# A change to a kernel

A Trainium2 kernel in Tile. Each change is traced through the code before it is run; then its result is given, and at the end why.

## The inputs

From the reference program:

~~~python
D_MODEL = 1024
BATCH = 1
SEQ = 512
DEPTH = 2
GRID_W = 64
ROPE_THETA = 10000.0
EPS = 1e-6
Q_BLOCK = 128
MLA_HEADS = 8
MLA_Q_LORA = 256
MLA_KV_LORA = 128
MLA_NOPE = 64
MLA_ROPE = 32
MLA_V = 64
MLA_QK = MLA_NOPE + MLA_ROPE
GQA_HEADS = 8
GQA_KV_HEADS = 2
GQA_HEAD_DIM = 64
POOL_WINDOWS = (2, 4, 8, 16)
POOL_GROUPS = 4
POOL_GROUP = 128
POOL_WIDTH = POOL_GROUPS * POOL_GROUP
N_BRANCH = 3
MLA_OUT = MLA_HEADS * MLA_V
GQA_OUT = GQA_HEADS * GQA_HEAD_DIM
D_FF = 2816
CONV_W = 3
IN_SIZES = (MLA_Q_LORA, MLA_KV_LORA, MLA_ROPE,
            GQA_HEADS * GQA_HEAD_DIM, GQA_KV_HEADS * GQA_HEAD_DIM, GQA_KV_HEADS * GQA_HEAD_DIM,
            POOL_WIDTH, N_BRANCH * D_MODEL)
IN_WIDTH = (MLA_Q_LORA + MLA_KV_LORA + MLA_ROPE
            + (GQA_HEADS + 2 * GQA_KV_HEADS) * GQA_HEAD_DIM
            + POOL_WIDTH + N_BRANCH * D_MODEL)
kernel_name = 'hybrid_mla_gqa_pool_convffn_encoder'
_drawn_inputs = setup_inputs
def setup_inputs(seed: int = 0) -> dict:
    key = jax.random.key(seed)
    ks = jax.random.split(key, 24)
    f32 = jnp.float32
    def dense(k, shape, fan_in):
        return jax.random.normal(k, shape, f32) * (fan_in ** -0.5)
    def gain(k, shape):
        return 1.0 + 0.1 * jax.random.normal(k, shape, f32)
    L = DEPTH
    conv_center = jnp.zeros((CONV_W, 1), f32).at[CONV_W // 2].set(1.0)
    return {
        'x': jax.random.normal(ks[0], (BATCH, SEQ, D_MODEL), f32),
        'attn_norm_g': gain(ks[1], (L, D_MODEL)),
        'w_in': dense(ks[2], (L, D_MODEL, IN_WIDTH), D_MODEL),
        'mla_q_norm_g': gain(ks[3], (L, MLA_Q_LORA)),
        'mla_w_uq': dense(ks[4], (L, MLA_Q_LORA, MLA_HEADS * MLA_QK), MLA_Q_LORA),
        'mla_kv_norm_g': gain(ks[5], (L, MLA_KV_LORA)),
        'mla_w_ukv': dense(ks[6], (L, MLA_KV_LORA, MLA_HEADS * (MLA_NOPE + MLA_V)), MLA_KV_LORA),
        'mla_q_head_g': gain(ks[7], (L, MLA_QK)),
        'mla_k_head_g': gain(ks[8], (L, MLA_QK)),
        'gqa_q_head_g': gain(ks[9], (L, GQA_HEAD_DIM)),
        'gqa_k_head_g': gain(ks[10], (L, GQA_HEAD_DIM)),
        'pool_w': dense(ks[11], (L, POOL_GROUPS, POOL_GROUP, POOL_GROUP), POOL_GROUP),
        'pool_scale': gain(ks[12], (L, POOL_WIDTH)),
        'w_branch_mla': dense(ks[13], (L, MLA_OUT, D_MODEL), MLA_OUT),
        'w_branch_gqa': dense(ks[14], (L, GQA_OUT, D_MODEL), GQA_OUT),
        'w_branch_pool': dense(ks[15], (L, POOL_WIDTH, D_MODEL), POOL_WIDTH),
        'w_out': dense(ks[16], (L, D_MODEL, D_MODEL), D_MODEL),
        'ffn_norm_g': gain(ks[17], (L, D_MODEL)),
        'ffn_w_up': dense(ks[18], (L, D_MODEL, 2 * D_FF), D_MODEL),
        'ffn_conv_w': conv_center[None] + 0.3 * jax.random.normal(ks[19], (L, CONV_W, 2 * D_FF), f32),
        'ffn_conv_b': 0.01 * jax.random.normal(ks[20], (L, 2 * D_FF), f32),
        'ffn_w_down': dense(ks[21], (L, D_FF, D_MODEL), D_FF),
    }
def setup_inputs(seed=0):
    import zlib
    import numpy as np
    out = dict(_drawn_inputs(seed))
    spreads = {}
    factors = {'mla_q_norm_g': 7.654,
     'mla_kv_norm_g': 4.207,
     'mla_q_head_g': 6.963,
     'mla_k_head_g': 6.554,
     'gqa_q_head_g': 8.0,
     'gqa_k_head_g': 8.0,
     'ffn_conv_b': 5.543}
    for name, (base, spread) in spreads.items():
        noise = np.random.default_rng([zlib.crc32(name.encode()), seed]).standard_normal(out[name].shape)
        drawn = base * np.exp(spread * noise) if base else spread * noise
        out[name] = __import__('jax').numpy.asarray(drawn.astype(out[name].dtype))
    for name, factor in factors.items():
        out[name] = (out[name] * factor).astype(out[name].dtype)
    return out
~~~

## The kernel

This version passes the check below. Parts that the changes do not touch are left out, as marked.

~~~python
import heapq
from contextlib import ExitStack
import numpy as np
import concourse.bass as bass
import concourse.tile as tile
from concourse import mybir
from concourse._compat import with_exitstack
F32 = mybir.dt.float32
F32R = mybir.dt.float32r
I32 = mybir.dt.int32
AF = mybir.ActivationFunctionType
ALU = mybir.AluOpType
AX = mybir.AxisListType
PSUM = bass.MemoryType.PSUM
P = 128
T = 512
D = 1024
KC = D // P
# ... lines 19 to 21 left out
D_FF = 2816
FC = D_FF // P
WINDOWS = (2, 4, 8, 16)
SLOT = 512
NSLOT = 47
WIDE = 528
NWIDE = 5
RAW = 3
EXTRA = (("q", 2, (2, 5)), ("n", 2, (6, 7)), ("v", 1, (1, 3)))
SOONER = {1: 3 * KC, 0: 6 * KC}
LAG = {2: 1, 1: 4, 0: 8}
PRO = 0.47
PRE_A = 16
PRE_B = 8
# ... lines 36 to 41 stand in the diff
PLAN = {"gqa": (-4.2, -1.0, -0.2, 0.0, 0.65, 2.411, 4.57, 32.003)}
LEAD = {"mla": (1.2, 14)}
D_OUT, D_IN, D_LAT = 3.2, 4.0, 6.0
D_FREE, D_SUM = 0.8, 2.0
REST = 0.4
W_BIAS = 2.54
C_BIAS = 0.0
PRM_AG, PRM_FG, PRM_PS, PRM_CQ, PRM_CKV = 0, 8, 16, 20, 22
PRM_W0 = 23
PRM_W1 = PRM_W0 + 2 * FC
PRM_W2 = PRM_W1 + 2 * FC
PRM_B = PRM_W2 + 2 * FC
PRM_MQ = PRM_B + 2 * FC
# ... lines 55 to 57 left out
def _order(br):
    r, lag = [], LAG[br]
    for m in range(KC + lag):
        r += [(k, pos.index(m)) for k, b, pos in EXTRA if b == br and m in pos]
        if m < KC:
# ... lines 63 to 67 left out
UNITS = {"g": KC, "b": 4, "q": 4, "n": 2, "v": 2}
def _widths():
    r = [384] * KC + [T] * 8 + [T] * KC + [288] * 4 + [T] + [288] * 4
    for br in (2, 1, 0):
        late = []
        for k, _ in _order(br):
            if k in "nv":
                late = WIDTHS[k]
            else:
                r += WIDTHS[k][:1] + late + WIDTHS[k][1:]
                late = []
    return r + [T] * (2 * KC) + [T] * (4 * FC) + [T] * (2 * FC)
def _seven():
# ... lines 81 to 87 stand in the diff
    for wd in _widths() * L:
        if len(slots) <= KC or slots[-1] + wd > 1024:
            slots.append(0)
        pieces.append((len(slots) - 1, slots[-1], wd))
        slots[-1] += wd
    return pieces, slots
class Filler:
    def __init__(self, gen, total):
        self.gen, self.total, self.done = gen, total, 0
    def step(self):
        if self.done < self.total:
# ... lines 99 to 105 left out
    def finish(self):
        self.upto(self.total)
        for _ in self.gen:
            raise AssertionError("more units than said")
class Clock:
    SEM = 0.15
    def __init__(self):
        self.now, self.n, self.heap, self.busy = 0.0, 0, [], False
        self.fin, self.free, self.ready = 0.0, {}, {}
# ... lines 115 to 123 left out
    def took(self, engine, cost, lock=None):
        start = self.now + (0.0 if self.source is None else 0.13 if self.source == engine else self.SEM)
        start = max(start, self.free.get(engine, 0.0))
        self.free[engine] = start + cost
# ... lines 128 to 133 left out
        self.fin = max(self.fin, self.free[engine])
    def pop(self):
        t, _, fn = heapq.heappop(self.heap)
        keep, self.now = self.now, t
        busy, self.busy = self.busy, True
        self.fin = t
# ... lines 140 to 148 left out
    def done(self, *key):
        self.ready[key] = self.fin + self.SEM
    def need(self, *keys):
        for k in keys:
            while k not in self.ready:
                self.pop()
            self.to(self.ready[k])
    def has(self, *keys):
        return all(self.ready.get(k, 1e9) <= self.now for k in keys)
    def chain(self, *steps, after=0.2):
        def go(n, source=None, since=None):
            if n == len(steps):
                return
            keys, fn = steps[n] if isinstance(steps[n], tuple) else ((), steps[n])
            late = [self.ready.get(k, self.now + 0.5) for k in keys]
            if late and max(late) > self.now:
                self.at(max(late) - self.now, lambda: go(n))
                return
            eng, most = self.gives_way.get(fn, (None, 0.0))
            since = self.now if since is None else since
            if self.free.get(eng, 0.0) > self.now + 0.02 and self.now < since + most:
                self.at(self.free[eng] - self.now, lambda: go(n, source, since))
                return
            self.fin, self.source, self.last = self.now, source, None
            fn()
            source, self.source = self.last, None
            self.at(max(0.0, self.fin - self.now), lambda: go(n + 1, source))
        self.at(after, lambda: go(0))
# ... lines 177 to 182 left out
        self.ck, self.eng, self.kind, self.table = ck, eng, kind, 0
# ... lines 184 to 194 left out
    def activation(self, out, in_, func, **k):
        t = self.TABLE.get(func)
        if t and t != self.table and not (t == 2 and func is AF.Tanh and self.table == 3):
            self.table = t
            self.ck.took(self.kind, 1.28)
        self._count(out, 0.00082, (0.08 if in_.space is PSUM else 0.107) + 0.1 * sum(not isinstance(v, float) for v in k.values()))
        return self.eng.activation(out, in_, func, **k)
# ... lines 202 to 204 left out
    def tensor_tensor(self, out, *a):
        self._two(out, *a, ins=a[:2])
        return self.eng.tensor_tensor(out, *a)
# ... lines 208 to 231 left out
def trunk(ctx: ExitStack, tc: tile.TileContext, x, w, prm, gb, cst, pad, out):
    nc = tc.nc
    ctx.enter_context(tc.manual_schedule())
    ck = Clock()
    at, need, done, chain, low = ck.at, ck.need, ck.done, ck.chain, ck.low
    V, A, G = Engine(ck, nc.vector, "DVE"), Engine(ck, nc.scalar, "ACT"), Engine(ck, nc.gpsimd, "Pool")
    PE, SY = nc.tensor, nc.sync
    cp = ctx.enter_context(tc.tile_pool(name="cp", bufs=1))
    rawp = ctx.enter_context(tc.tile_pool(name="rawp", bufs=RAW))
    hlp = ctx.enter_context(tc.tile_pool(name="hlp", bufs=LA + 3))
# ... lines 242 to 247 left out
    def slot(name, dt=F32):
        uid[0] += 1
        t = sp.tile([P, SLOT], dt, tag="s", name=f"{name}_{uid[0]}")
        return t
    def wide(name):
        uid[0] += 1
        return wp.tile([P, WIDE], F32, tag="w", name=f"{name}_{uid[0]}")
    def small(name, shape, dt=F32, bufs=2):
        uid[0] += 1
        t = sm.tile(shape, dt, tag=name, name=f"{name}_{uid[0]}", bufs=bufs)
        return t
    nbank = {"acc": 2, "S": 1, "ST": 2, "AV": 2, "mi": 1}
    banks = {k: [0.0] * n for k, n in nbank.items()}
    def ps(tag):
        while not banks[tag]:
            ck.pop()
        ck.to(heapq.heappop(banks[tag]))
        uid[0] += 1
        t = pp.tile([P, T], F32, tag=tag, name=f"ps_{tag}_{uid[0]}", bufs=nbank[tag])
        return t
# ... lines 268 to 272 left out
    def free(tag):
        heapq.heappush(banks[tag], ck.fin + ck.SEM)
# ... lines 275 to 278 left out
    st = {"dma": 0, "split": 0, "use": 0}
    raws, halves, pool_only = {}, {}, [False]
    seven, sums = _seven(), []
    def w_dma():
        i = st["dma"]
        t = slot("raw") if i < KC else rawp.tile([P, 1024], F32, tag="raw", name=f"raw{i}")
        SY.dma_start(t[:, :swidth[i]], w[int(soff[i]):int(soff[i + 1])].rearrange("(p c) -> p c", p=P))
        raws[i] = t
        st["dma"] += 1
    def w_split():
        j = st["split"]
        sl, off, wd = pieces[j]
        while st["dma"] <= sl:
# ... lines 292 to 294 left out
        lo = hlp.tile([P, T], F32R, tag="wl", name=f"wl{j}")
        ck.fin = ck.now
        if j == 0:
            V.tensor_copy(hi[:, :wd], r)
        else:
            A.activation(hi[:, :wd], r, AF.Copy)
        e = V if j < KC else G if j < KC + 3 or pool_only[0] else pick(W_BIAS, ck.fin + ck.SEM)
        ck.free[e.kind] = max(ck.free.get(e.kind, 0.0), ck.fin + ck.SEM)
        e.tensor_tensor(lo[:, :wd], r, f(hi[:, :wd]), ALU.subtract)
        done("w", j)
        if j + 1 == len(pieces) or pieces[j + 1][0] > sl:
            at(max(0.0, ck.free[e.kind] - ck.now) + D_FREE, lambda: w_upto(sl + 1 + RAW))
        halves[j] = (hi, lo)
        st["split"] += 1
    def w_seven():
        j = st["split"]
        sl, off, wd = pieces[j]
        while st["dma"] <= sl:
            w_dma()
# ... lines 314 to 344 stand in the diff
        t = max(t, ck.now)
        dve, pool = (max(t, ck.free.get(e, 0.0)) for e in ("DVE", "Pool"))
        return V if dve + 0.61 + bias < pool + 1.18 else G
    def w_upto(n):
        while st["dma"] < min(len(swidth), n):
            w_dma()
    def w_ahead(j):
        while st["split"] <= min(j, len(pieces) - 1):
            (w_seven if seven[st["split"]] else w_split)()
    def wnext():
        j = st["use"]
        n, held = j, 1 + seven[j]
        while j > LA and n + 1 < len(pieces) and held + 1 + seven[n + 1] <= (LA + 3 if any(seven[j:n + 2]) else LA + 1):
            n += 1
# ... lines 359 to 365 stand in the diff
        ck.to(ck.now + rhs.shape[-1] / 2400.0 + 0.0135)
    def turn(o, src):
        PE.transpose(o, src, ident)
        ck.to(ck.now + 0.108)
    def mm3(o, lh, ll, rh, rl, start, stop):
        mm(o, lh, rh, start, False)
        mm(o, lh, rl, False, False)
        mm(o, ll, rh, False, stop)
    XM = cp.tile([P, KC, T], F32, tag="XM", name="XM")
    HH = cp.tile([P, KC, T], F32R, tag="HH", name="HH")
    HL = cp.tile([P, KC, T], F32R, tag="HL", name="HL")
    unit = cp.tile([P, P], F32R, tag="unit", name="unit")
    C = cp.tile([P, NCST], F32, tag="C", name="C")
    xsp = dp.tile([KC, P, T], F32, tag="xsp", name="xsp")
# ... lines 380 to 386 left out
    def split(hi, lo, src, scale=None, eng=None):
        steps = []
        if scale is None:
            steps.append(lambda: A.activation(hi, src, AF.Copy))
            steps.append(lambda: (eng or V).tensor_tensor(lo, src, f(hi), ALU.subtract))
        else:
            steps.append(lambda: A.activation(hi, src, AF.Copy, scale=scale))
            steps.append(lambda: V.scalar_tensor_tensor(lo, src, scale, f(hi), ALU.mult, ALU.subtract))
        return steps
    def norm_steps(gen, kc, g, sq):
# ... lines 397 to 399 left out
        def hi():
            A.activation(hh, xk, AF.Copy, scale=g)
            if sq is not None:
                A.activation(t[:, :T], xk, AF.Square)
        def lo():
            V.scalar_tensor_tensor(hl, xk, g, f(hh), ALU.mult, ALU.subtract)
            done("H", gen, kc)
        def add():
            if kc > 0:
                G.tensor_tensor(sq[:, :T], sq[:, :T], t[:, :T], ALU.add)
            done("sq", gen, kc)
        return [hi, lo, add]
# ... lines 412 to 435 left out
    def norm_begin(gen, sq):
        part = small("prt", [P, 16])
        parts[gen] = part
        chain(([("sq", gen, kc) for kc in range(KC)], lambda: V.tensor_reduce(
            part, sq[:, :T].rearrange("p (j r) -> p j r", r=32), AX.X, ALU.add, apply_transpose=True)),
              lambda: done("prt", gen), after=0.0)
    def norm_finish(gen, out, force=False):
        if gen not in parts or not (force or ck.ready.get(("prt", gen), 1e9) + D_SUM <= ck.now):
            return
        need(("prt", gen))
        s2 = ps("S")
        mm(s2[:, :16], C[:, C_GRP:C_GRP + P], parts.pop(gen), True, True)
        a, a4 = small("fac", [P, 16]), small("fac4", [P, 16])
        rt, rbc = out["rt"], out["rbc"] = small("rt", [P, 4]), slot("rbc")
        def mean():
            V.tensor_scalar(a, s2[:, :16], 1.0 / D, EPS, ALU.mult, ALU.add)
            free("S")
        def tokens():
            V.tensor_tensor(a4, a, C[:, C_SEL:C_SEL + 16], ALU.mult)
            V.tensor_reduce(rt, a4.rearrange("p (b g) -> p b g", g=4), AX.X, ALU.add)
            done("rt", gen)
        def rows():
            V.transpose(rbc[:, :T].rearrange("p (j r) -> p j r", r=32), bc(a.unsqueeze(2), [P, 16, 32]))
            done("rbc", gen)
        chain(mean, lambda: G.tensor_tensor(a, a, bc(mhalf, [P, 16]), ALU.pow), tokens, rows, after=0.3)
    def copy(out, in_, psum=True, bias=C_BIAS):
# ... lines 462 to 468 left out
        else:
            A.activation(out, in_, AF.Copy)
    parts = {}
    def bc(ap, shape):
        return ap.to_broadcast(shape)
    def rope_steps(dst, src, cs, sn, shape, half, eng2, eng=None):
        hold = []
        def parts():
            t2 = slot("rp2")
# ... lines 478 to 481 left out
            t2v = t2[:, :n].rearrange(lead, **dict(zip("ba" if len(shape) == 4 else "b", (shape[-1], shape[-2]))))
            hold.append(t2v)
            one, two = (Ellipsis, slice(0, half)), (Ellipsis, slice(half, 2 * half))
# ... lines 485 to 488 left out
        def add():
            if dst is src:
                V.tensor_tensor(dst, src, cs, ALU.mult)
            (eng or eng2).tensor_tensor(dst, dst, hold[0], ALU.add)
        return [parts, add]
    def layer(l, sq, xsrc):
        pr = prms[l]
        G1, G2 = 2 * l, 2 * l + 1
        MQ, MK = [[cp.tile([P, 4, 4, 96], F32, tag=f"{n}{g}", name=f"{n}{g}") for g in range(2)] for n in ("MQ", "MK")]
# ... lines 498 to 504 left out
        def tables():
# ... lines 506 to 510 left out
            for tb, o in zip(tabs, (0, 128)):
                for i, c0 in ((0, C_CG), (1, C_SG)):
                    G.tensor_tensor(
                        tb[:, 256 * i:256 * i + 256].rearrange("p (b f) -> p b f", b=4),
                        C[:, c0:c0 + 256].rearrange("p (b f) -> p b f", b=4),
                        bc(gt[:, None, o + 64 * i:o + 64 * i + 64], [P, 4, 64]), ALU.mult)
            for n, (o, c0) in enumerate(((256 + 64, C_CM), (352, C_SM), (384 + 64, C_CM), (480, C_SM))):
                G.tensor_tensor(
                    tabm[:, 128 * n:128 * n + 128].rearrange("p (b f) -> p b f", b=4),
                    C[:, c0:c0 + 128].rearrange("p (b f) -> p b f", b=4),
# ... lines 521 to 525 left out
        def tok_major(banks, wd, between=None):
            for kc in range(KC):
# ... lines 528 to 530 left out
                need(("H", G1, kc))
                if st["use"] <= 2:
                    late = ((HH, wl), (HL, wh)) if kc == 0 else ((HL, wh), (HH, wl))
                    for n, (x_, w_) in enumerate(((HH, wh), *late)):
                        for b in range(4):
                            mm(banks[b][:, :wd], x_[:, kc, b * P:b * P + P], w_[:, :wd], n == 0 and kc == 0, False)
                    continue
                for b in range(4):
                    bs = slice(b * P, b * P + P)
                    mm3(banks[b][:, :wd], HH[:, kc, bs], HL[:, kc, bs], wh[:, :wd], wl[:, :wd],
                        kc == 0, kc == KC - 1)
        def feat_major(acc, gen):
            for kc in range(KC):
                if kc:
                    yield
                if kc % 4 == 0:
                    wh, wl = wnext()
                need(("H", gen, kc))
                ws = slice((kc % 4) * P, (kc % 4) * P + P)
                mm3(acc, wh[:, ws], wl[:, ws], HH[:, kc, :], HL[:, kc, :], kc == 0, kc == KC - 1)
        def run(gen):
            for _ in gen:
# ... lines 553 to 555 left out
        latb = [ps(t) for t in ltags]
# ... lines 557 to 560 left out
        mx = [slot("mx") for _ in range(4)]
        ssc = small("ssc", [P, 4, 2])
        ssr = small("ssr", [P, 40])
        def lat_evac(b):
            A.activation(mx[b][:, :384], latb[b][:, :384], AF.Copy, scale=rtok(b))
# ... lines 566 to 569 left out
        def lat_mean():
            for c0, n in ((0, 256), (1, 128)):
                V.tensor_scalar(ssc[:, :, c0:c0 + 1], ssc[:, :, c0:c0 + 1], 1.0 / n, EPS, ALU.mult, ALU.add)
        def lat_norm(b):
            A.activation(mx[b][:, 0:256], mx[b][:, 0:256], AF.Copy, scale=ssc[:, b, 0:1])
            A.activation(mx[b][:, 256:384], mx[b][:, 256:384], AF.Copy, scale=ssc[:, b, 1:2])
# ... lines 576 to 582 left out
        def pool_steps(g, acc, tag):
# ... lines 584 to 594 left out
            def window(step):
                c0, c1 = rng[step]
# ... lines 597 to 626 left out
        def lat_turn():
# ... lines 628 to 643 left out
            steps = []
# ... lines 645 to 668 left out
        def gq_square(b):
            j = slot("gqs")
            A.activation(j[:, :T], gqb[b], AF.Square, scale=rtok(b))
            def sums():
# ... lines 673 to 732 left out
        def kv_evac(b):
# ... lines 734 to 737 left out
            def lo():
# ... lines 739 to 746 left out
        def gk_turn():
            kT = ps("S")
# ... lines 749 to 756 left out
            def lo():
# ... lines 758 to 768 left out
        def gates(br, okey, odst, mode):
            hold = {}
            def gate(m):
# ... lines 772 to 779 left out
            def branch(m):
                acc = ps("acc")
# ... lines 782 to 794 left out
                def add():
                    (V if mode == "last" else G).tensor_tensor(XM[:, m, :], XM[:, m, :], t[:, :T], ALU.add)
                def fin():
# ... lines 798 to 810 left out
            for k, m in _order(br):
# ... lines 812 to 815 left out
                more, first = True, tick
# ... lines 817 to 840 left out
                acc = ps("acc")
# ... lines 842 to 851 left out
        def q_out(g, b, acc):
# ... lines 853 to 856 left out
            def sums():
# ... lines 858 to 860 left out
        def q_norm(g):
# ... lines 862 to 868 left out
            def part(o, i):
# ... lines 870 to 874 left out
        def make_n(g):
# ... lines 876 to 881 left out
                acc = ps("acc")
# ... lines 883 to 893 left out
            def sums():
# ... lines 895 to 904 left out
        def n_out(g, p, acc):
# ... lines 906 to 910 left out
            def sums():
# ... lines 912 to 932 left out
                acc = ps("acc")
                two_blocks(acc, lh, ll, wh, wl, p)
                v_out(g, p, acc)
        def v_out(g, p, acc):
# ... lines 937 to 948 left out
            def lo():
# ... lines 950 to 959 left out
        def block_turn(what, h, srcs, n, rest=None):
# ... lines 961 to 979 left out
        def mla_turn(what, h):
            m, rest = (MQ[h // 4], pad[0]) if what == "tq" else (MK[h // 4], pad[1])
            chain(([("mq" if what == "tq" else "mk", l, h // 4)], lambda: None),
                  *block_turn(what, h, [(0, 4, m[:, :, h % 4, :])], 3, rest), after=0.0)
        def attention(kind, fill, okey, odst):
# ... lines 985 to 1002 left out
            def t_q(h):
# ... lines 1004 to 1009 left out
                def lo():
# ... lines 1011 to 1016 left out
            def t_pair(h):
# ... lines 1018 to 1021 left out
                    tp = ps("mi")
# ... lines 1023 to 1026 left out
                steps = []
                for i in range(2):
# ... lines 1029 to 1035 left out
                    def lo(i=i, qa=qa, qb=qb, own=own, other=other):
# ... lines 1037 to 1051 left out
            def t_k(h):
# ... lines 1053 to 1061 left out
                def lo():
# ... lines 1063 to 1072 left out
                sc = ps("S")
# ... lines 1074 to 1090 left out
            def a_part(h, k):
# ... lines 1092 to 1096 left out
                if k == 0:
                    both = small("nmt", [P, P], bufs=1)
# ... lines 1099 to 1120 left out
            def b_part(h, k):
# ... lines 1122 to 1128 left out
                for n, (a_, b_) in enumerate(pairs):
                    PE.matmul(sc, lhsT=s[a_][:, kb_], rhs=s[b_][:, :T], start=False, stop=n == len(pairs) - 1,
                              skip_group_check=True)
# ... lines 1132 to 1149 left out
            def weights(h, k, sc, release):
# ... lines 1151 to 1158 left out
                def lo():
                    V.tensor_tensor(pl[:, :T], sc, f(ph[:, :T]), ALU.subtract)
                    done(*key("pl", h, k))
                def rest():
# ... lines 1163 to 1195 left out
            def o_out(h):
# ... lines 1197 to 1199 left out
                raw, sums = ot
# ... lines 1201 to 1210 left out
                def add():
                    if h == 7:
                        V.scalar_tensor_tensor(raw[:, :T], sums[:, :T], warm, raw[:, :T], ALU.mult, ALU.add)
                        return
                    for j in (0, 64):
                        G.memset(sums[j:j + 1, :T], 0.0)
                    G.tensor_tensor(raw[:, :T], raw[:, :T], sums[:, :T], ALU.add)
                steps = [low(copies, 1.5, "ACT") if kind in LEAD else copies]
                if h % 2 == 1:
# ... lines 1220 to 1222 left out
                    steps += [way(0, lambda: V.transpose(turned[:, :T], sums[:, :T])),
                              lambda: V.reciprocal(inv, turned[:, :T].rearrange("p (b f) -> p b f", f=32)[:, :, 0])]
                    steps += [add, lambda: (A.activation(inv[32:64], inv[0:32], AF.Copy),
                                            A.activation(inv[96:128], inv[64:96], AF.Copy))]
                    steps += [way(0, lambda: V.transpose(sums[:, :T].rearrange("p (b f) -> p b f", f=32),
                                                         bc(inv.unsqueeze(2), [P, 16, 32])))]
                    steps += [lambda: (V if h == 7 else G).tensor_tensor(raw[:, :T], raw[:, :T], sums[:, :T], ALU.mult),
                              *split(oh[:, :T], ol[:, :T], raw[:, :T], eng=V if h == 7 else G),
                              lambda: done(okey, l, h // 2)]
                chain(*steps)
            def held_banks():
# ... lines 1234 to 1239 left out
                issued = set()
                for h in range(8):
# ... lines 1242 to 1245 left out
                    if not gqa or h % 2 == 0:
                        task(t_q, h, keys=q, bank="mi" if gqa and h == 0 else None, after=[(a_part, h - 1, 3)] if h else ())
# ... lines 1248 to 1262 left out
                def can(fn, args, keys, margin, bank, after, fills):
# ... lines 1264 to 1267 left out
                    if not all(ck.ready.get(k, 1e9) + margin <= ck.now for k in keys):
# ... lines 1269 to 1272 left out
                while todo:
                    for n, z in enumerate(todo):
# ... lines 1275 to 1300 left out
            def waits(fn, h, k=None):
                if fn is go_turn:
                    return [], None
                if fn is t_q:
                    if gqa and h == 0:
                        return [("gqn", l, b) for b in range(4)], "mi"
# ... lines 1307 to 1309 left out
                if fn is s_max:
                    return [key("q", h)] + [key("kh", h)] * (not gqa), "S"
                if fn is probs:
                    return [key("m", h), key("q", h)] + [key("kl", h)] * (not gqa), ("ST", "mi")
# ... lines 1314 to 1320 left out
            f0, first = fill.done, plan[0][0]
            for pos, fn, args in plan:
                target = f0 + (fill.total - f0) * min(1.0, (stretch(pos) - stretch(first)) / (end - stretch(first)))
# ... lines 1324 to 1329 left out
        def units(br):
            return sum(UNITS[k] for k, _ in _order(br))
        rest = {br: Filler(gates(br, *a), units(br)) for br, a in ((1, ("og", ogqa, "add")), (0, ("om", omla, "last")))}
        def beside(now, br):
            yield from now
            for _ in range(SOONER[br]):
                rest[br].step()
# ... lines 1337 to 1341 left out
        fa = Filler(beside(gates(2, "op", opool, "first"), 1), units(2) + SOONER[1])
# ... lines 1343 to 1355 left out
        fb = Filler(beside(left(rest[1]), 0), units(1) - SOONER[1] + SOONER[0])
# ... lines 1357 to 1361 left out
        rest[0].finish()
        pool_only[0] = False
        sq = slot("sq")
        tags = ("acc", "ST", "AV", "mi", "S")
        accs = {}
        for m, part in OUT_ORDER:
            tag = tags[m % 3]
            acc = accs[m] = accs.pop(m, None) or ps(tag)
            wh, wl = wnext()
            for kc in range(4 * part, 4 * part + 4):
                need(("mrg", l, kc))
                ws = slice((kc % 4) * P, (kc % 4) * P + P)
                mm3(acc, wh[:, ws], wl[:, ws], merged[kc][0][:, :T], merged[kc][1][:, :T], kc == 0, kc == KC - 1)
            if part == 0:
# ... lines 1376 to 1379 left out
            chain(resid, *norm_steps(G2, m, col(PRM_FG + m), sq))
        act, gated, fin, whole = {}, {}, {}, {}
# ... lines 1382 to 1386 left out
        def up_evac(c, part, acc, tag):
            ci = c + part * FC
            u, a = slot("u"), slot("a")
            def scale():
                V.tensor_tensor(u[:, :T], acc, fin["rbc"][:, :T], ALU.mult)
                free(tag)
            steps = [
                ([("rbc", G2)], scale),
# ... lines 1395 to 1400 left out
            if part == 0:
                def gate():
                    A.activation(a[:, :T], a[:, :T], AF.Silu)
                    gated[c] = a
                    done("gate", l, c)
                chain(*steps, gate)
                return
            p = c // 2
            if c % 2 == 0:
# ... lines 1410 to 1412 left out
                hs_ = slice(256 * (p % 2), 256 * (p % 2) + 256)
                act[p] = [z[:, hs_] for z in act["half"]]
                h, lo_ = act[p]
                def prod():
                    V.tensor_tensor(a[:, :T], a[:, :T], gated.pop(c)[:, :T], ALU.mult)
                    done("first", l, p)
                chain(*steps, ([("gate", l, c)], prod), *split(h, lo_, a[:, :256], eng=G), lambda: done("acth", l, p))
                return
            qt = ring[turn_[0] % 3]
            turn_[0] += 1
            q = ps(qt)
            t12, t34 = slot("t12"), slot("t34")
            new = [place("ah") for _ in range(6)]
            act[p] += new
            b21, b22 = q[:, :256], q[:, 256:]
# ... lines 1428 to 1435 stand in the diff
            def qfree():
                left2[0] -= 1
                if not left2[0]:
                    free(qt)
# ... lines 1440 to 1462 stand in the diff
                    banks_[b] = (tag, ps(tag))
                o = banks_[b][1][:, 256 * at_:256 * at_ + 256]
                i, k = left_[n]
                ws = slice(k * P, k * P + P)
# ... lines 1467 to 1497 stand in the diff
        turn_, n = [0], 0
        norm_begin(G2, sq)
        sq = None if last else slot("sq")
        def finish(m):
            SY.dma_start(out[m] if last else xsp[m], XM[:, m, :])
            if not last:
# ... lines 1504 to 1519 stand in the diff
                    products(k // 2, m, banks_, k == c0)
                unite(m, banks_, finish if c1 == FC else None)
        sums.clear()
        free("mi")
        free("S")
        return sq
    sq = slot("sq")
    nc.scalar.dma_start(prms[0][:, :PRM_W0], prm[0][:, :PRM_W0])
    warm = small("warm", [P, 1], bufs=1)
    ones = slot("ones", F32R)[:, :P]
# ... lines 1530 to 1539 left out
    idle = ps("mi")
    for _ in range(8):
        PE.matmul(idle, lhsT=ones, rhs=ones[:, None, :].to_broadcast([P, 4, P]), start=True, stop=True)
    free("mi")
    for kc in range(KC):
# ... lines 1545 to 1550 left out
    for j in range(KC):
        at(3.7 + 1.85 * (j > 0) + 1.5 * max(0, j - 1), lambda j=j: w_ahead(j))
    sqt, btags = {}, (None, "AV", "AV", "mi", "S", "AV", "AV", "mi")
    def square(kc):
        sqt[kc] = ps(btags[kc]) if kc else sq[:, :T]
# ... lines 1556 to 1562 left out
    for kc in range(KC):
        chain(*norm_steps(0, kc, prms[0][:, PRM_AG + kc:PRM_AG + kc + 1], None)[:2], after=3.4 + 1.27 * kc)
        at(8.6 + 0.72 * kc if kc < 5 else 9.0 + 1.27 * kc, lambda kc=kc: square(kc))
    chain(*[([("sqt", kc)], lambda kc=kc: sum_up(kc)) for kc in range(KC)], after=9.0)
# ... lines 1567 to 1570 left out
    assert st["use"] == len(pieces), st
def _blocks(wm, kcs):
    n = wm.shape[1]
    return wm.reshape(kcs, P, n).transpose(1, 0, 2).reshape(P, kcs * n)
def _cut(a):
    return [a[:, c:c + T] for c in range(0, a.shape[1], T)]
def _pack_weights(i):
    res = []
    for l in range(L):
        cq, ckv, kr, gq, gk, gv, pool, gate = np.split(
            i["w_in"][l], np.cumsum([256, 128, 32, 512, 128, 128, 512]), axis=1)
        def rows(*parts):
            wm = np.concatenate(parts, axis=1)
            return [wm[kc * P:kc * P + P] for kc in range(KC)]
        res += rows(cq, ckv)
        for g in range(4):
            res += _cut(_blocks(pool[:, g * P:g * P + P], KC))
        res += rows(gq)
        res += rows(gk, gv, kr)
        res.insert(len(res) - 4, i["pool_w"][l].transpose(1, 0, 2).reshape(P, T))
# ... lines 1591 to 1593 left out
        for br in (2, 1, 0):
            for k, m in _order(br):
                c = slice(m * P, m * P + P)
                if k == "g":
                    a, b = _cut(_blocks(gate[:, br * D:(br + 1) * D][:, c], KC))
                    res += [a] + late + [b]
                    late = []
                elif k == "b":
                    res += _cut(_blocks(wb[br][:, c], 4))
                elif k == "q":
                    res += [uq[kc * P:kc * P + P, m * 384:m * 384 + 384] for kc in range(2)]
                else:
                    c = slice(0, 64) if k == "n" else slice(64, P)
                    late = [ukv[:, 4 * m:4 * m + 4, c].reshape(P, 256)]
        for m, part in OUT_ORDER:
# ... lines 1609 to 1621 stand in the diff
    for (sl, _, _), a in zip(pieces, res):
        slots[sl].append(a)
    return np.concatenate([np.concatenate(a, axis=1).reshape(-1) for a in slots])
def _pack_params(i):
    def cols(v):
        return v.reshape(L, -1, P).transpose(0, 2, 1)
    def ones_after(v):
        return np.concatenate([v[:, :64], np.ones((L, 64), np.float32)], axis=1)
    cw = i["ffn_conv_w"]
    prm = np.concatenate([cols(i["attn_norm_g"]), cols(i["ffn_norm_g"]), cols(i["pool_scale"]),
                          cols(i["mla_q_norm_g"]), cols(i["mla_kv_norm_g"]),
                          cols(cw[:, 0]), cols(cw[:, 1]), cols(cw[:, 2]), cols(i["ffn_conv_b"]),
                          cols(ones_after(i["mla_q_head_g"])), cols(ones_after(i["mla_k_head_g"]))], axis=2)
    def swap(v):
        n = v.shape[1] // 2
        return np.concatenate([v[:, n:], v[:, :n]], axis=1)
    gq, gk, mq, mk = i["gqa_q_head_g"], i["gqa_k_head_g"], i["mla_q_head_g"], i["mla_k_head_g"]
    gbv = np.concatenate([gq, swap(gq), gk, swap(gk), mq, swap(mq[:, 64:]), mk, swap(mk[:, 64:])], axis=1)
    return np.ascontiguousarray(prm), np.ascontiguousarray(gbv)
def _tables(rot):
# ... lines 1642 to 1644 left out
    ang = np.concatenate([(t // GRID_W).astype(np.float32)[:, None] * inv,
                          (t % GRID_W).astype(np.float32)[:, None] * inv], axis=1).astype(np.float64)
# ... lines 1647 to 1649 left out
    return tok(np.concatenate([c, c], axis=1)), tok(np.concatenate([-s, s], axis=1))
def _constants():
# ... lines 1652 to 1663 left out
    return np.concatenate([np.eye(P, dtype=np.float32), cg, sg, cm, sm, edge, group, sel], axis=1)
def kernel(**inputs):
# ... lines 1666 to 1669 left out
    arrays = {
        "x": np.ascontiguousarray(i["x"][0].T).reshape(KC, P, T),
# ... lines 1672 to 1680 left out
    aps["out"] = nc.dram_tensor("out", (KC, P, T), F32, kind="ExternalOutput").ap()
# ... lines 1682 to 1686 left out
~~~

## The check

Each version is built for the chip and then run in the instruction-level simulator with its race detector on. The run must end, and the outputs must be finite and agree with the reference within bounds. A version can fail by a data race, a semaphore race, a deadlock, NaN or inf, wrong values, a read of memory that it has not written, or a refusal by the build. The simulator fills memory that was never written with NaN and refuses most reads of bytes that still belong to an earlier tile. Tile gives a tile its slot at its first write; tiles of one tag take their slots in the order in which the code first writes them, while other ready work may be reordered; a deadlock over slots is found when the kernel is built.

## Change 1, to the kernel above

~~~diff
--- before.py
+++ after.py
@@ -36,6 +36,9 @@
 LA = 3
 END = object()
 HALVES = ((0, 12), (12, 22))
+def _ups(c0, c1):
+    r = [(c, part) for c in range(c0, c1) for part in range(2)]
+    return r[c0 > 0:] + ([(c1, 0)] if c1 < FC else [])
 OUT_ORDER = [(0, 0), (1, 0), (0, 1), (1, 1)] + [(m, h) for m in range(2, KC) for h in range(2)]
 RSQRT_BITS = 1597463007.0
 SLACK = 35
@@ -81,7 +84,7 @@
     n = len(_widths()) - 6 * FC
     r = [False] * n
     for c0, c1 in HALVES:
-        r += [False] * (4 * (c1 - c0)) + [True] * (2 * (c1 - c0))
+        r += [False] * (2 * len(_ups(c0, c1))) + [True] * (2 * (c1 - c0))
     return r * L
 def _stream():
     pieces, slots = [], []
@@ -314,31 +317,30 @@
         r = raws[sl][:, off:off + wd]
         his, los = ([hlp.tile([P, T], F32R, tag=t, name=f"{t}{j}_{n}") for n in range(2)] for t in ("wh", "wl"))
         s = sums[j % 2]
-        a11, a12, a22, a21 = (r[:, n * P:n * P + P] for n in range(4))
-        s1, s2, s3, s4 = (s[:, n * P:n * P + P] for n in range(4))
+        a12, a11, a21 = (r[:, n * P:n * P + P] for n in (0, 2, 3))
+        s1, s2, s4 = (s[:, n * P:n * P + P] for n in (0, 2, 3))
         def first():
-            A.activation(s3, a21, AF.Copy)
+            A.activation(s2, a21, AF.Copy)
             done("a21", j)
             A.activation(his[0][:, :384], r[:, :384], AF.Copy)
         def rest():
             e = pick(W_BIAS)
             e.tensor_tensor(los[0][:, :384], r[:, :384], f(his[0][:, :384]), ALU.subtract)
+            done("wa", j)
             if j + 1 == len(pieces) or pieces[j + 1][0] > sl:
                 at(max(0.0, ck.free[e.kind] - ck.now) + D_FREE, lambda: w_upto(sl + 1 + RAW))
-        def add():
-            V.tensor_tensor(s1, s3, a22, ALU.add)
-        def sub():
-            V.tensor_tensor(s2, s1, a11, ALU.subtract)
+        def both():
+            V.tensor_tensor(s[:, :256].rearrange("p (a b) -> p a b", a=2), s2[:, None, :].to_broadcast([P, 2, P]),
+                            r[:, P:3 * P].rearrange("p (a b) -> p a b", a=2), ALU.subtract)
         def third():
-            V.tensor_tensor(s3, a11, s3, ALU.subtract)
+            V.tensor_tensor(s2, a11, s1, ALU.subtract)
         def fourth():
             V.tensor_tensor(s4, a12, s2, ALU.subtract)
         def lo():
             V.tensor_tensor(los[1], s, f(his[1]), ALU.subtract)
             done("w", j)
-        ck.ready.setdefault(("w", j - 2), 0.0)
-        chain(([("w", j - 2)], first), rest, after=0.0)
-        chain(([("a21", j)], add), sub, third, fourth, lambda: A.activation(his[1], s, AF.Copy), lo, after=0.01)
+        chain(([("w", j - 2)] if seven[j - 2] else [], first), rest, after=0.0)
+        chain(([("a21", j)], both), third, fourth, lambda: A.activation(his[1], s, AF.Copy), lo, after=0.01)
         halves[j] = his + los
         st["split"] += 1
     def pick(bias, t=0.0):
@@ -359,7 +361,8 @@
             held += 1 + seven[n]
         w_ahead(n)
         st["use"] += 1
-        need(("w", j))
+        if not seven[j]:
+            need(("w", j))
         return halves.pop(j)
     def mm(o, lhsT, rhs, start, stop):
         PE.matmul(o, lhsT=lhsT, rhs=rhs, start=start, stop=stop)
@@ -1428,8 +1431,8 @@
             t1, t2, t3, t4 = t12[:, :256], t12[:, 256:T], t34[:, :256], t34[:, 256:T]
             def prod():
                 V.tensor_tensor(q, a[:, :T], gated.pop(c)[:, :T], ALU.mult)
-            def diff(o, x_, y_):
-                return lambda: V.tensor_tensor(o, x_, y_, ALU.subtract)
+            def diff(o, x_, y_, op=ALU.subtract):
+                return lambda: V.tensor_tensor(o, x_, y_, op)
             def end(k):
                 return lambda: done("act", l, p, k)
             left2 = [2]
@@ -1440,23 +1443,28 @@
             def turns():
                 eng = V if c + 1 in (HALVES[0][1], HALVES[1][1]) else G
                 w0 = whole.pop(p)
-                chain(diff(t3, b22, w0[:, 256:T]), diff(t4, t2, b21), lambda: (done("q", l, p), qfree()),
+                chain(diff(t3, b22, w0[:, 256:T], ALU.add), diff(t4, b21, t2), qfree,
                       *split(new[4][:, :T], new[5][:, :T], t34[:, :T], eng=eng), end(2), after=0.0)
                 chain(*split(new[2][:, :T], new[3][:, :T], t12[:, :T], eng=eng), end(1), after=0.0)
             w0 = whole[p]
             chain(([("first", l, p)], diff(t1, w0[:, 256:T], w0[:, :256])), after=0.5)
-            chain(*steps, ([("gate", l, c)] + [("q", l, p - 1), ("act", l, p - 1, 0)] * (p > 0), prod), diff(t2, b22, t1), turns,
+            chain(*steps, ([("gate", l, c)], prod), diff(t2, b22, t1, ALU.add), turns,
                   *split(new[0][:, :T], new[1][:, :T], q), lambda: (done("act", l, p, 0), qfree()))
         def products(kp, m, banks_, first):
+            j = st["use"]
             his, los = (lambda z: (z[:2], z[2:]))(wnext())
-            need(("acth", l, kp), *[("act", l, kp, k) for k in range(3)])
             bh, bl, ah, al, ch, cl, dh, dl = act[kp]
             lo_, hi_ = slice(0, 256), slice(256, T)
             right = {1: (bh, bl), 2: (ah[:, lo_], al[:, lo_]), 3: (ah[:, hi_], al[:, hi_]), 4: (dh[:, hi_], dl[:, hi_]),
                      5: (ch[:, lo_], cl[:, lo_]), 6: (ch[:, hi_], cl[:, hi_]), 7: (dh[:, lo_], dl[:, lo_])}
-            left_ = {1: (0, 0), 2: (0, 1), 3: (1, 3), 4: (0, 2), 5: (1, 0), 6: (1, 1), 7: (1, 2)}
-            for n in (1, 2, 3, 4, 5, 6, 7):
-                b, at_ = divmod(n - 1, 2)
+            bank_ = {2: (0, 0), 3: (0, 1), 1: (1, 0), 6: (1, 1), 4: (2, 0), 5: (2, 1), 7: (3, 0)}
+            left_ = {1: (0, 2), 2: (0, 0), 3: (1, 3), 4: (0, 1), 5: (1, 0), 6: (1, 2), 7: (1, 1)}
+            from_ = {1: ("acth", l, kp), 2: ("act", l, kp, 0), 3: ("act", l, kp, 0), 4: ("act", l, kp, 2),
+                     5: ("act", l, kp, 1), 6: ("act", l, kp, 1), 7: ("act", l, kp, 2)}
+            seen = set()
+            for n in (2, 1, 3, 6, 5, 4, 7):
+                b, at_ = bank_[n]
+                need(from_[n], (("wa", "w")[left_[n][0]], j))
                 if b not in banks_:
                     tag = ring[turn_[0] % 3]
                     turn_[0] += 1
@@ -1467,31 +1475,27 @@
                 lh, ll = his[i][:, ws], los[i][:, ws]
                 rh, rl = right[n]
                 for q, (x_, y_) in enumerate(((lh, rh), (lh, rl), (ll, rh))):
-                    PE.matmul(o, lhsT=x_, rhs=y_, start=first and at_ == 0 and q == 0, stop=False, skip_group_check=True)
+                    PE.matmul(o, lhsT=x_, rhs=y_, start=first and b not in seen and q == 0, stop=False, skip_group_check=True)
                     ck.to(ck.now + 0.12)
+                seen.add(b)
         def unite(m, banks_, then):
             x0, x1 = XM[:, m, :], XM[:, m + 1, :]
             (t0, b0), (t1, b1), (t2, b2), (t3, b3) = (banks_[n] for n in range(4))
-            u = slot("u2")
-            p1, u2 = u[:, :256], u[:, 256:T]
-            lo_, hi_ = slice(0, 256), slice(256, T)
+            u, v = slot("u2"), slot("u3")
+            p1, u2, u3 = u[:, :256], u[:, 256:T], v[:, :256]
+            hi_ = slice(256, T)
             rush = then is not None and l == L - 1 and m == KC - 2
-            def twice(z):
-                return z[:, None, :].to_broadcast([P, 2, 256])
             def pair(z):
                 return z.rearrange("p (a b) -> p a b", a=2)
-            def add(o, z, op=ALU.add):
-                return lambda: V.tensor_tensor(o, o, z, op)
+            def add(o, y_, z, e=V):
+                return lambda: e.tensor_tensor(o, y_, z, ALU.add)
             e = V if rush else G
-            chain(lambda: A.activation(p1, b0[:, lo_], AF.Copy), add(x0[:, lo_], b0[:, lo_]), add(x0[:, lo_], b0[:, hi_]),
-                  lambda: free(t0),
-                  add(x0[:, hi_], b1[:, lo_]), add(x1[:, lo_], b1[:, hi_], ALU.subtract), lambda: free(t1),
-                  lambda: V.tensor_tensor(u2, p1, b2[:, hi_], ALU.add),
-                  add(x0[:, hi_], b2[:, lo_]), add(x1[:, hi_], b2[:, lo_]), lambda: free(t2),
-                  lambda: V.tensor_tensor(pair(x1), pair(x1), twice(b3[:, lo_]), ALU.add), lambda: free(t3),
-                  lambda: e.tensor_tensor(x0[:, hi_], x0[:, hi_], u2, ALU.add),
-                  lambda: then and then(m),
-                  lambda: e.tensor_tensor(pair(x1), pair(x1), twice(u2), ALU.add),
+            chain(lambda: A.activation(p1, b1[:, :256], AF.Copy), after=0.0)
+            chain(add(x0, x0, b0), lambda: free(t0), add(u2, p1, b1[:, hi_]), lambda: free(t1),
+                  add(x0[:, hi_], x0[:, hi_], b2[:, hi_]), add(x1, x1, b2), lambda: free(t2),
+                  add(u3, u2, b3[:, :256]), lambda: free(t3),
+                  add(x0, x0, u[:, :T], e), lambda: then and then(m),
+                  lambda: e.tensor_tensor(pair(x1), pair(x1), u3[:, None, :].to_broadcast([P, 2, 256]), ALU.add),
                   lambda: then and then(m + 1), after=0.0)
         last = l == L - 1
         ring = ("acc", "ST", "AV")
@@ -1504,16 +1508,15 @@
                 chain(*norm_steps(G2 + 1, m, prms[l + 1][:, PRM_AG + m:PRM_AG + m + 1], sq), after=0.0)
         for c0, c1 in HALVES:
             room[:] = spare
-            for c in range(c0, c1):
-                for part in range(2):
-                    tag = ring[turn_[0] % 3]
-                    turn_[0] += 1
-                    acc = ps(tag)
-                    for i, _ in enumerate(feat_major(acc, G2)):
-                        norm_finish(G2, fin, turn_[0] == 3 and i == 6)
-                    if turn_[0] == 3:
-                        sums[:] = [ps("mi"), ps("S")]
-                    up_evac(c, part, acc, tag)
+            for c, part in _ups(c0, c1):
+                tag = ring[turn_[0] % 3]
+                turn_[0] += 1
+                acc = ps(tag)
+                for i, _ in enumerate(feat_major(acc, G2)):
+                    norm_finish(G2, fin, turn_[0] == 3 and i == 6)
+                if turn_[0] == 3:
+                    sums[:] = [ps("mi"), ps("S")]
+                up_evac(c, part, acc, tag)
             for m in range(0, KC, 2):
                 banks_ = {}
                 for k in range(c0, c1, 2):
@@ -1609,13 +1612,13 @@
             res.append(_cut(_blocks(i["w_out"][l][:, m * P:m * P + P], KC))[part])
         up, dn = i["ffn_w_up"][l], i["ffn_w_down"][l]
         for c0, c1 in HALVES:
-            for c in range(c0, c1):
-                for o in (0, D_FF):
-                    res += _cut(_blocks(up[:, o + c * P:o + c * P + P], KC))
+            for c, part in _ups(c0, c1):
+                o = part * D_FF + c * P
+                res += _cut(_blocks(up[:, o:o + P], KC))
             for m in range(0, KC, 2):
                 for k in range(c0, c1, 2):
                     res.append(np.concatenate([dn[a * P:a * P + P, b * P:b * P + P] for a, b in
-                                               ((k, m), (k + 1, m), (k + 1, m + 1), (k, m + 1))], axis=1))
+                                               ((k + 1, m), (k + 1, m + 1), (k, m), (k, m + 1))], axis=1))
     pieces, swidth = _stream()
     assert [a.shape[1] for a in res] == [wd for _, _, wd in pieces]
     slots = [[] for _ in swidth]
~~~

### Trace

1. The hunks, in order.
- `_ups`: unit (12,0) moves to the end of half 0.
- `_seven`: False counts follow `_ups`.
- `w_seven`: new block order in `r`, new sums in PSUM tile `s` ("mi"/"S"), new key "wa", conditional wait on ("w", j-2).
- `wnext`: no ("w", j) wait for seven pieces.
- `diff` takes an op; t2, t3, t4 are redefined; `prod` loses the ("q", p-1) and ("act", p-1, 0) waits.
- `products`: new `left_`, `bank_`, order, per-product waits, `start` from `seen`.
- `unite`: new sums, extra slot `v` (tag "s").
- The up loop uses `_ups`.
- `_pack_weights`: `_ups` order and new block order.

2. Piece counts. `_ups(0,12)` is (0,0)…(11,1),(12,0), 25 units. `_ups(12,22)` drops (12,0) and appends nothing, 19 units. That gives 50+38 = 88 = 4·FC False pieces and 24+20 = 44 = 2·FC True pieces, equal to `6 * FC`. Packer, `_seven` and loop all call `_ups`, and every width is T. `turn_[0] == 3` still falls on (1,0), so `sums` is set long before the first seven piece.

3. Weight blocks. Packed order is (k+1,m),(k+1,m+1),(k,m),(k,m+1), i.e. r0=a12, r1=a22, r2=a11, r3=a21 under the old names. This matches `n in (0, 2, 3)`. Column blocks of `s`:
- `first`: block 2 = a21.
- `both`: block 0 = a21−a22 = d, block 1 = a21−a11.
- `third`: block 2 = a11−d.
- `fourth`: block 3 = a12−a11+d.
All four blocks are written before `his[1]` and `lo` read the whole of `s`. In `both` the output (columns 0–255) is disjoint from `s2` (256–383). Each of `both`, `third` and `fourth` has one PSUM input and an fp32 PSUM output, within the limits of the Trainium skill's page "PSUM — Partial Sum Buffer".

4. Right-hand sides, with b11, b12 the halves of `w0`: t1 = b12−b11, t2 = b22+t1, t3 = b22+b12, t4 = b21−t2. From `left_` and `right`:
P1 = a11·b11, P2 = a12·b21, P3 = (a12−a11+d)·b22, P4 = a22·t4, P5 = d·t1, P6 = (a11−d)·t2, P7 = (a21−a11)·t3.
Banks: b0=[P2|P3], b1=[P1|P6], b2=[P4|P5], b3=[P7|unused].

5. Does `unite` rebuild the four blocks?
- u2 = P1+P6 = a11·t3 − d·t2. u3 = u2+P7 = a21·t3 − d·t2 = a21·b11 + a22·t2.
- x0 low: P2 (from `b0`) + p1 (from `u[:, :T]`) = a12·b21 + a11·b11. Correct.
- x0 high: P3 + P5 + u2. Here P5 − d·t2 = −d·b22, so the sum is a11·b22 + a11·b12 − d·b22 + (a12−a11+d)·b22 = a11·b12 + a12·b22. Correct.
- x1 low: P4 + u3 = a22·b21 + a21·b11. Correct.
- x1 high: P5 + u3 = a21·b12 − a21·b11 − a22·t1 + a21·b11 + a22·(b22+t1) = a21·b12 + a22·b22. Correct.
The identities hold per k pair, so they hold for the PSUM sums over k.

6. Written-bits. On the first k: n=2 starts b0, n=1 starts b1, n=3 and n=6 find their bank in `seen`, n=5 starts b2 at columns 256–511, n=4 follows without start at 0–255, n=7 starts b3. The same PSUM page states that a start clears the bits of the whole bank and that a later matmul overwrites where bits are clear, so P4's first matmul overwrites. Each bank gets one start, on its first matmul. For later k, `first` is False and everything accumulates. Only `b3[:, :256]` is read from the half-written bank.

7. Is a weight half read before its write is traced, now that `wnext` skips the wait? `j = st["use"]` is taken before `wnext` increments it, so it names the same piece. Products 2, 1, 4 use `his[0]`/`los[0]` columns below 384 and call `need(("wa", j))`, which `rest` sets after `first` and the `los[0]` write. Products 3, 6, 5, 7 use index 1 and need ("w", j), set in `lo`. `from_` maps 2,3→act 0 (q), 5,6→act 1 (t12), 4,7→act 2 (t34), 1→acth, agreeing with `right`.

8. Reuse of `sums[j % 2]`. Inside a run, `first` of j waits for ("w", j−2), so the last read of `s` is traced before the overwrite and Tile orders the two. For the first two pieces of half 1, 38 plain pieces lie between the runs and the look-ahead holds at most 6 halves, so all "w" keys of the earlier run were already needed. The dropped `setdefault` leaves no key unset.

9. Removed waits of `prod`. Each pair owns its `q = ps(qt)`, `t12`, `t34` and `new`. `qfree` still runs twice, after t4 and after the split of q, then `free(qt)`. Can t2 be traced before t1? The t1 chain starts 0.5 after the evac and needs ("first", p), from an evac two units (about 11 model µs) earlier, whereas t2 follows `scale`, the conv steps and `prod`. t1 comes first, also for p=6, where (12,1), (13,0), (13,1) run in order.

10. `unite` ordering. The `p1` chain is queued first with the same `after=0.0`, so the copy is traced before `add(u2, p1, b1[:, hi_])`. That read of p1 puts the DVE access to b1 behind the ACT access, and `free(t1)` follows both. Meanwhile DVE reads b0, another bank. The steps on `G` touch only XM, `u` and `v`, all in SBUF. `u3` is written by `add(u3, u2, b3[:, :256])` before its read.

11. PSUM ring. One m takes four of the six "acc"/"ST"/"AV" banks, in order b0…b3. The next m takes two free banks and then waits for `free(t0)`, which needs only the first add. The accumulator of (12,0) is freed by `scale`. No cycle forms.

12. Slots of tag "s". `gated[12]` now lives through the down products of half 0, and `v` adds a short-lived slot: about two more of 47. `place` and `spare` are left out, so the total cannot be formed.

13. Weighing. The algebra, start flags, counts and keys all close. The riskiest new access is the `los[1]`/`his[1]` read after `wnext` dropped its wait, closed by `need(from_[n], (("wa", "w")[left_[n][0]], j))`. A slot deadlock from step 12 is possible but not shown by any printed line. The version is expected to pass.

Verdict before the run: it passes the check (chance of passing: 83 in 100).

### Result

The version passed the check.

## Why change 1 passed

A near version read memory that it had not written, or went out of bounds:

~~~text
RuntimeError: Attempt to read data for sbuf tensor wl181_1_5831 (id: 1072) accessed memory that's potentially conflicting with
  - wl179_1_5727 (line 318, id: 1051)
~~~

From that version to this one:

~~~diff
--- before.py
+++ after.py
@@ -340,6 +340,5 @@
             V.tensor_tensor(los[1], s, f(his[1]), ALU.subtract)
             done("w", j)
-        ck.ready.setdefault(("w", j - 2), 0.0)
-        chain(([("w", j - 2)], first), rest, after=0.0)
+        chain(([("w", j - 2)] if seven[j - 2] else [], first), rest, after=0.0)
         chain(([("a21", j)], both), third, fourth, lambda: A.activation(his[1], s, AF.Copy), lo, after=0.01)
         halves[j] = his + los
~~~

The weak place is the matmul read of `his[1]`/`los[1]` in `products`. Tile draws dependencies from accesses in the order the code traces them, so the write in `lo` must be traced before that read. Only `need(from_[n], (("wa", "w")[left_[n][0]], j))` forces this, and by the code `need` blocks only `while k not in self.ready`.

The near version keeps `ck.ready.setdefault(("w", j - 2), 0.0)`. The look-ahead in `wnext` holds `LA + 3` = 6 halves, which is three seven pieces, so `wnext` for piece j may split j+2. That enters ("w", j) at 0.0 whenever `lo` of j has not yet run. `need` then returns at once. The message fits: `wl181_1` is `los[1]` of piece 181, read while its bytes belong to `wl179_1`. The message names neither the reader nor the setter. In the printed code only the `products` matmuls read `los[1]`, and only the split of piece 183 can enter ("w", 181) before `lo` runs.

In this version only `done("w", j)` in `lo` sets the key for a seven piece, and `if seven[j - 2] else []` drops the wait only where j−2 is a plain piece, whose key `w_split` has already set, so `setdefault` changed nothing there. Where it entered a key early, `setdefault` also voided the wait on `first` that guards `sums[j % 2]`.

The earlier passing kernel had the `setdefault` too. There `lo` had likely already run on the model clock, which is timing rather than a guard (not run).

On a chip. No chip run of this version is shown, and a pass in the simulator leaves that open.

The trace in hindsight. Step 7 decided it: the index 1 products wait on ("w", j), set in `lo`. Step 8 examined the dropped `setdefault` only for unset keys and missed that keeping it would have voided that wait. Recounted: 50+38 = 88 and 24+20 = 44 pieces; 2×24×0.227 ≈ 11 µs; the four block sums of step 5 hold. Step 9 rested on model timing, the left-out conv steps and the left-out `place`; step 10 on the left-out tie order of `at`; step 12 on left-out `spare`. The result settles the slot doubt of step 12 and the trace orders of steps 9 and 10 for this build.

To carry over. When a change moves or relies on a trace-time wait for a readiness key, list every line that sets that key, defaults included, and run the look-ahead by hand to see whether one can set it before the producing write is traced.
